# Sharing the first modulation products among PE, Pool and DVE, and moving the reciprocals of the first norm and the last q tile

A Trainium2 kernel in raw Bass, reviewed for correctness before it was run.

## The reference

~~~python
import jax, jax.numpy as jnp
from jax import lax
import numpy as np
D_MODEL = 1024
BATCH = 1
SEQ = 1024
DEPTH = 2
N_A_LAYERS = DEPTH // 2
N_B_LAYERS = DEPTH - N_A_LAYERS
CHUNK = 128
GMLP_WIDTH = 2 * D_MODEL
GMLP_GROUPS = 8
N_HEADS = 16
HEAD_DIM = D_MODEL // N_HEADS
D_FF = 4 * D_MODEL
Q_BLOCK = 128
MOD_INIT = 0.5
EPS = 1e-6
kernel_name = "yoco_gmlp_stickbreaking_hybrid"
def _rmsnorm(x, g):
    xf = x.astype(jnp.float32)
    y = xf * lax.rsqrt(jnp.mean(xf * xf, axis=-1, keepdims=True) + EPS)
    return (y * g.astype(jnp.float32)).astype(x.dtype)
def _modulate(h, shift, scale):
    return h * (1 + scale[:, None, :]) + shift[:, None, :]
def _gmlp_mixer(h, w_in, v_norm_g, w_s, b_s, w_out):
    B, S, _ = h.shape
    uv = jax.nn.gelu(h @ w_in, approximate=False)
    u, v = jnp.split(uv, 2, axis=-1)
    v = _rmsnorm(v, v_norm_g)
    n_chunks = S // CHUNK
    v = v.reshape(B, n_chunks, CHUNK, GMLP_GROUPS, GMLP_WIDTH // GMLP_GROUPS)
    w_causal = jnp.tril(w_s)
    z = jnp.einsum("gts,bnsgc->bntgc", w_causal, v) + b_s.T[None, None, :, :, None]
    z = z.reshape(B, S, GMLP_WIDTH)
    return (u * z) @ w_out
def _stick_breaking(q, k, v):
    S = q.shape[2]
    scale = HEAD_DIM ** -0.5
    outs = []
    for blk in range(S // Q_BLOCK):
        t0 = blk * Q_BLOCK
        n_keys = t0 + Q_BLOCK
        qb = q[:, :, t0:n_keys]
        kb = k[:, :, :n_keys]
        vb = v[:, :, :n_keys]
        z = jnp.einsum("bhtd,bhsd->bhts", qb, kb,
                       preferred_element_type=jnp.float32) * scale
        t_pos = t0 + jnp.arange(Q_BLOCK)[:, None]
        s_pos = jnp.arange(n_keys)[None, :]
        causal = s_pos < t_pos
        log_beta = jax.nn.log_sigmoid(z)
        log_keep = jnp.where(causal, jax.nn.log_sigmoid(-z), 0.0)
        between = lax.cumsum(log_keep, axis=3, reverse=True) - log_keep
        weights = jnp.where(causal, jnp.exp(log_beta + between), 0.0)
        outs.append(jnp.einsum("bhts,bhsd->bhtd", weights.astype(vb.dtype), vb))
    return jnp.concatenate(outs, axis=2)
def setup_inputs(seed: int = 0) -> dict:
    key = jax.random.key(seed)
    ks = jax.random.split(key, 20)
    D = D_MODEL
    W = GMLP_WIDTH
    def nrm(k, shape, s):
        return jax.random.normal(k, shape, jnp.float32) * s
    return {
        "x": nrm(ks[0], (BATCH, SEQ, D), 1.0),
        "c": nrm(ks[1], (BATCH, D), 1.0),
        "mod_w": nrm(ks[2], (DEPTH, D, 6 * D), MOD_INIT * D ** -0.5),
        "mod_b": nrm(ks[3], (DEPTH, 6 * D), 0.02),
        "norm_g": 1.0 + nrm(ks[4], (DEPTH, 2, D), 0.02),
        "mlp_w_up": nrm(ks[5], (DEPTH, D, D_FF), D ** -0.5),
        "mlp_w_down": nrm(ks[6], (DEPTH, D_FF, D), D_FF ** -0.5),
        "a_w_in": nrm(ks[7], (N_A_LAYERS, D, 2 * W), D ** -0.5),
        "a_v_norm_g": 1.0 + nrm(ks[8], (N_A_LAYERS, W), 0.02),
        "a_w_spatial": nrm(ks[9], (N_A_LAYERS, GMLP_GROUPS, CHUNK, CHUNK), CHUNK ** -0.5),
        "a_b_spatial": 1.0 + nrm(ks[10], (N_A_LAYERS, GMLP_GROUPS, CHUNK), 0.02),
        "a_w_out": nrm(ks[11], (N_A_LAYERS, W, D), W ** -0.5),
        "kv_mod_w": nrm(ks[12], (D, 2 * D), MOD_INIT * D ** -0.5),
        "kv_mod_b": nrm(ks[13], (2 * D,), 0.02),
        "kv_norm_g": 1.0 + nrm(ks[14], (D,), 0.02),
        "kv_w": nrm(ks[15], (D, 2 * D), D ** -0.5),
        "k_norm_g": 1.0 + nrm(ks[16], (HEAD_DIM,), 0.02),
        "b_w_q": nrm(ks[17], (N_B_LAYERS, D, D), D ** -0.5),
        "q_norm_g": 1.0 + nrm(ks[18], (N_B_LAYERS, HEAD_DIM), 0.02),
        "b_w_out": nrm(ks[19], (N_B_LAYERS, D, D), D ** -0.5),
    }
def reference(x, c, mod_w, mod_b, norm_g, mlp_w_up, mlp_w_down, a_w_in, a_v_norm_g,
              a_w_spatial, a_b_spatial, a_w_out, kv_mod_w, kv_mod_b, kv_norm_g, kv_w,
              k_norm_g, b_w_q, q_norm_g, b_w_out):
    B, S, D = x.shape
    k_shared = None
    v_shared = None
    for layer in range(DEPTH):
        mod = c @ mod_w[layer] + mod_b[layer]
        sh1, sc1, g1, sh2, sc2, g2 = jnp.split(mod, 6, axis=-1)
        h = _modulate(_rmsnorm(x, norm_g[layer, 0]), sh1, sc1)
        if layer < N_A_LAYERS:
            i = layer
            y = _gmlp_mixer(h, a_w_in[i], a_v_norm_g[i], a_w_spatial[i],
                            a_b_spatial[i], a_w_out[i])
        else:
            j = layer - N_A_LAYERS
            q = (h @ b_w_q[j]).reshape(B, S, N_HEADS, HEAD_DIM)
            q = _rmsnorm(q, q_norm_g[j]).transpose(0, 2, 1, 3)
            o = _stick_breaking(q, k_shared, v_shared)
            y = o.transpose(0, 2, 1, 3).reshape(B, S, D) @ b_w_out[j]
        x = x + g1[:, None, :] * y
        h = _modulate(_rmsnorm(x, norm_g[layer, 1]), sh2, sc2)
        y = jnp.square(jax.nn.relu(h @ mlp_w_up[layer])) @ mlp_w_down[layer]
        x = x + g2[:, None, :] * y
        if layer == N_A_LAYERS - 1:
            kv_shift, kv_scale = jnp.split(c @ kv_mod_w + kv_mod_b, 2, axis=-1)
            hk = _modulate(_rmsnorm(x, kv_norm_g), kv_shift, kv_scale)
            k_all, v_all = jnp.split(hk @ kv_w, 2, axis=-1)
            k_shared = _rmsnorm(k_all.reshape(B, S, N_HEADS, HEAD_DIM),
                                k_norm_g).transpose(0, 2, 1, 3)
            v_shared = v_all.reshape(B, S, N_HEADS, HEAD_DIM).transpose(0, 2, 1, 3)
    return x
_drawn_inputs = setup_inputs
def setup_inputs(seed=0):
    import zlib
    import numpy as np
    out = dict(_drawn_inputs(seed))
    spreads = {}
    factors = {'norm_g': 2.775,
     'a_v_norm_g': 8.0,
     'a_b_spatial': 7.583,
     'kv_mod_b': 6.496,
     'kv_norm_g': 8.0,
     'k_norm_g': 8.0,
     'q_norm_g': 8.0}
    for name, (base, spread) in spreads.items():
        noise = np.random.default_rng([zlib.crc32(name.encode()), seed]).standard_normal(out[name].shape)
        drawn = base * np.exp(spread * noise) if base else spread * noise
        out[name] = __import__('jax').numpy.asarray(drawn.astype(out[name].dtype))
    for name, factor in factors.items():
        out[name] = (out[name] * factor).astype(out[name].dtype)
    return out
~~~

## The kernel before

This version passed the check below.

Parts that the change does not touch are left out, as marked.

~~~python
import numpy as np
from contextlib import ExitStack
import concourse.bass as bass
from concourse import mybir
F32 = mybir.dt.float32
F32R = mybir.dt.float32r
ACT = mybir.ActivationFunctionType
ALU = mybir.AluOpType
AX = mybir.AxisListType
P = 128
D = 1024
S = 1024
KT = D // P
HALF = S // 2
W = 2 * D
GROUPS = 8
CHUNK = 128
NCHUNK = S // CHUNK
CT = W // P
FF = 4 * D
HEADS = 16
HD = D // HEADS
EPS = 1e-6
RING = 4
AHEAD = 3
T_V = 0
T_U = T_V + W // P
T_G = T_U + W // P
T_M0 = T_G + W // P
T_KV_V = T_M0 + 2 * (FF // P)
T_K = T_KV_V + D // P
T_Q = T_K + D // P
T_O = T_Q + D // P
T_M1 = T_O + D // P
TILES = T_M1 + 2 * (FF // P)
(SH1A, SC1A, G1A, SH2A, SC2A, G2A, SHKV, SCKV, SH1B, SC1B, G1B, SH2B, SC2B, G2B) = range(0, 14 * KT, KT)
MODS = 14 * KT
MOD_FIRST = 2 * KT
NORMS = ((SH1A, SC1A), (SH2A, SC2A), (SHKV, SCKV), (SH1B, SC1B), (SH2B, SC2B))
U_V = 0
U_SP = U_V + W // P // 2 * NCHUNK
U_U = U_SP + 2 * NCHUNK
U_G = U_U + W // P // 2 * NCHUNK
U_M0 = U_G + 4 + 3 * 12 + 8
U_KV_V = U_M0 + 8 * 12
U_K = U_KV_V + 4 * NCHUNK
U_Q = U_K + KT
U_O = U_Q + KT
U_M1 = U_O + KT
def gate_unit(q, j):
    return U_G + 4 + 12 * q + (3 if q < 3 else 2) * j
def turn_unit(q, j):
    return U_G + j if q == 0 else gate_unit(q - 1, j) + 2
def unit_at(t):
    if t < T_U:
# ... lines 56 to 73 left out
STRIP = [sum((KT - j) * P for j in range(b)) for b in range(KT + 1)]
STRIPS = [7, 6, 5, 4, 0, 1, 2, 3]
PIECES = [(k, part, min((KT - b) * P - part * HALF, HALF)) for k, b in enumerate(STRIPS)
          for part in range(1 if b >= 4 else 2)]
GROUP = [(g, j) for g in (1, 0) for j in range(KT - 1, 4 * g - 1, -1)]
STEPS = len(GROUP)
POOL_SHARES, DVE_SHARES = [0, 1, 2, 3, 4, 6], [5, 7]
# ... lines 81 to 105 left out
def build(nc, xT, cT, wt, modw, modb, ng, vg, qkg, spw, spb, out):
    with ExitStack() as ctx:
# ... lines 108 to 116 left out
        sem = {n: ctx.enter_context(nc.semaphore(n)) for n in sem_names}
# ... lines 118 to 120 left out
        KB = 1024
        RX, RB, RH, RR, RW, RC = 0, 32 * KB, 96 * KB, 160 * KB, 192 * KB, 200 * KB
        X = at("X", [P, KT, S], F32, RX)
        H_HI = at("H_HI", [P, KT, S], F32R, RH)
        H_LO = at("H_LO", [P, KT, S], F32R, RH + 32 * KB)
        W_HI = at("W_HI", [P, 8, RING * P], F32R, RR)
        W_LO = at("W_LO", [P, 8, RING * P], F32R, RR + 16 * KB)
        RAW = at("RAW", [P, 2, 1024], F32, RW)
        MODRAW = at("MODRAW", [P, 8, P], F32, RC)
# ... lines 130 to 134 left out
        MODACC = small("MODACC", 2 * P)
        ONES = small("ONES", P)
        MODV = small("MODV", MODS)
        MODB = small("MODB", MODS)
        NG = small("NG", 5 * KT)
        GS = small("GS", 5 * KT)
        QKG = small("QKG", 2)
        CC = small("CC", KT)
        BS = small("BS", GROUPS)
        IDENT = small("IDENT", P)
        EPSC = small("EPSC", 1)
        ROOT = small("ROOT", 3)
        SS = small("SS", KT)
        RSTDV = small("RSTDV", KT)
        assert co[0] <= 212800, co[0]
        RS = at("RS", [P, S], F32, RB + 12 * KB)
        TT = at("TT", [P, 4, HALF], F32, RB + 4 * KB)
        HF = at("HF", [P, 4, HALF], F32, RB + 16 * KB)
        SUMSQ = at("SUMSQ", [P, S], F32, RB)
        SQ = at("SQ", [P, 2, S], F32, RB + 24 * KB)
        V = at("V", [P, NCHUNK, W], F32, RB)
        UZ_HI = [at(f"UZ_HI{e}", [P, 4, S], F32R, RH + 32 * KB * e) for e in range(2)]
        UZ_LO = [at(f"UZ_LO{e}", [P, 4, S], F32R, RH + 32 * KB * e + 16 * KB) for e in range(2)]
        HID_HI = [at(f"HID_HI{e}", [P, 4, S], F32R, RB + 32 * KB * e) for e in range(2)]
        HID_LO = [at(f"HID_LO{e}", [P, 4, S], F32R, RB + 32 * KB * e + 16 * KB) for e in range(2)]
        MOD0 = at("MOD0", [P, MOD_FIRST, 8, P], F32, RH)
        WS_HI = at("WS_HI", [P, GROUPS, CHUNK], F32R, RX)
        WS_LO = at("WS_LO", [P, GROUPS, CHUNK], F32R, RX + 4 * KB)
        VC_HI = at("VC_HI", [P, 3, W // 2], F32R, RX + 8 * KB)
        VC_LO = at("VC_LO", [P, 3, W // 2], F32R, RX + 20 * KB)
        GBC = at("GBC", [P, W], F32, RX + 24 * KB)
        VSQ = at("VSQ", [P, 2, 2 * P], F32, RX + 8 * KB)
        VSS = at("VSS", [P, NCHUNK, W // P // 2], F32, RX + 10 * KB)
        WS_RAW = at("WS_RAW", [P, GROUPS, CHUNK], F32, RX + 16 * KB)
        KSQ = at("KSQ", [P, S], F32, RB + 32 * KB)
        KRAW = at("KRAW", [P, 2, S], F32, RB + 36 * KB)
        KN = at("KN", [P, S], F32, RB + 44 * KB)
        KOUT = at("KOUT", [P, 2, S], F32R, RB + 48 * KB)
        VST = at("VST", [P, 2, 4, 2 * HD], F32R, RB + 56 * KB)
        BLK = at("BLK", [P, P], F32, RB + 60 * KB)
        QK = at("QK", [P, 4, S], F32R, RX)
        A = at("A", [P, 2, STRIP[KT]], F32, RH)
        KEEP = at("KEEP", [P, 4, S + 8], F32, RH + 36 * KB)
        VH = at("VH", [P, 2, NCHUNK, 2 * HD], F32R, RH + 36 * KB + 4 * (S + 8) * 4)
        AT_HI = at("AT_HI", [P, 3, HALF], F32R, RX + 16 * KB)
        AT_LO = at("AT_LO", [P, 3, HALF], F32R, RX + 22 * KB)
        OSUM = at("OSUM", [P, HALF], F32, RX + 28 * KB)
        SUMSQ3 = at("SUMSQ3", [P, S], F32, RH)
        SQ3 = at("SQ3", [P, 2, S], F32, RH + 4 * KB)
        OT_HI = at("OT_HI", [P, KT, S], F32R, RB)
        OT_LO = at("OT_LO", [P, KT, S], F32R, RB + 32 * KB)
        PS = ctx.enter_context(nc.psum_tensor("PS", [P, 8, HALF], F32))
        STAT = PS[:, 4:6, :]
        MODPS = PS[:, 6, 0:MODS]
        def acc(slot):
            return PS[:, 2 * slot:2 * slot + 2, :]
        def flat(ap):
            return ap.rearrange("p a b -> p (a b)")
        XD = nc.dram_tensor("x_scratch", [P, KT, S], F32).ap()
        VD = nc.dram_tensor("v_scratch", [HEADS, NCHUNK, P, 2 * HD], F32).ap()
        QKD = nc.dram_tensor("qk_scratch", [KT, P, 4, S], F32).ap()
# ... lines 196 to 207 left out
        def load_mod(sp, j):
            if j.i is not None or j.c >= 1:
                sp.wait_ge(sem["mod_red"], (j + MOD_FIRST).v)
            sp.dma_start(MODRAW[:], modw[(j + MOD_FIRST).v]).then_inc(sem["mod_in"], 16)
        def cut_hi(act, n):
            act.wait_ge(sem[f"raw_in{n % 2}"], ((n // 2) * 16 + 16).v)
            if n.i is not None or n.c >= RING:
                act.wait_ge(sem["acc_full"], read_before(n).v)
            act.activation(ring_view(W_HI, n), raw_view(n), ACT.Copy).then_inc(sem["w_hi"], 1)
        def cut_lo(dve, n):
            dve.wait_ge(sem["w_hi"], (n + 1).v)
            dve.tensor_tensor(ring_view(W_LO, n), raw_view(n), ring_view(W_HI, n).bitcast(F32),
                              ALU.subtract).then_inc(sem["w_lo"], 1)
        def mod_reduce(dve, j):
            dve.wait_ge(sem["mod_mul"], (j + 1).v)
            dve.wait_ge(sem["mod_mm"], (j + MOD_FIRST - 1).v)
            dve.tensor_reduce(MODACC[:, (j % 2) * P:(j % 2 + 1) * P], MODRAW[:].rearrange("p k c -> p c k"),
                              AX.X, ALU.add).then_inc(sem["mod_red"], 1)
        def mod_mm(pe, j):
            m = j + MOD_FIRST
            pe.wait_ge(sem["mod_red"], (m + 1).v)
            pe.matmul(PS[:, 6, bass.ds(m.v, 1)], MODACC[:, (j % 2) * P:(j % 2 + 1) * P], ONES[:, 0:1],
                      start=True, stop=True).then_inc(sem["mod_mm"], 1)
        block = ctx.enter_context(nc.Block())
        @block.sync
        def _(sp):
            for dst, src in ((CC, cT), (MODB, modb), (NG, ng), (BS, spb), (QKG, qkg)):
                sp.dma_start(dst[:], src).then_inc(sem["small_in"], 16)
            def load_m0(a):
                sp.dma_start(MOD0[:, 2 * a:2 * a + 2, :, :],
                             modw[2 * a:2 * a + 2].rearrange("m p k c -> p m k c")).then_inc(sem[f"m0_in{a}"], 16)
            load_m0(0)
            sp.dma_start(X[:, 0:4, :], xT[:, 0:4, :]).then_inc(sem["xa_in"], 16)
# ... lines 241 to 292 left out
            for kind, t0, c0 in ((1, T_K, 0), (0, T_Q, KT)):
                for j in range(KT):
                    load_raw(sp, Count(t0 + j + 5))
                    if c0 + j == 2 * KT - 1:
# ... lines 297 to 299 left out
                        for par in range(2):
                            load_v(Count(par), par)
                    sp.wait_ge(sem["kq_lo"], c0 + j + 1)
                    sp.dma_start(QKD[j, :, 2 * kind:2 * kind + 2, :], KOUT[:].bitcast(F32)).then_inc(sem["kq_out"], 16)
                    if kind == 0 and j == 1:
# ... lines 305 to 332 left out
                sp.dma_start(out[:, k, :], X[:, k, :]).then_inc(sem["y_out"], 16)
            sp.wait_ge(sem["y_out"], 16 * KT)
        @block.gpsimd
        def _(pool):
            pool.memset(ONES[:], 1.0).then_inc(sem["consts"], 1)
            pool.memset(EPSC[:], EPS).then_inc(sem["consts"], 1)
            pool.memset(IDENT[:], 0.0).then_inc(sem["ident_ok"], 1)
            pool.wait_ge(sem["ident_ok"], 1)
            pool.affine_select(out=IDENT[:], in_=IDENT[:], compare_op=ALU.not_equal, fill=1.0, base=0,
                               pattern=[[-1, P]], channel_multiplier=1).then_inc(sem["ident_ok"], 1)
            cb = CC[:].unsqueeze(2).to_broadcast([P, 8, P])
            pool.wait_ge(sem["small_in"], 80)
            for m in range(MOD_FIRST):
                if m not in (0, MOD_FIRST - 1):
                    pool.wait_ge(sem[f"m0_in{m // 2}"], 16)
                    pool.tensor_tensor(MOD0[:, m], MOD0[:, m], cb, ALU.mult).then_inc(sem["m0_mul_pool"], 1)
            def mod_products(first, stop):
                with pool.Fori(first, stop) as i:
                    j = Count(0, 1, i)
                    pool.wait_ge(sem["mod_in"], ((j + 1) * 16).v)
                    pool.tensor_tensor(MODRAW[:], MODRAW[:], cb, ALU.mult).then_inc(sem["mod_mul"], 1)
            def scale_x(r, s):
                for i in range(16):
                    n, k, b = i // 8, i % 8, 16 * r + i
                    if k == 0:
                        pool.wait_ge(sem["rs_done"], 4 * s + 2 * n + 2)
                    if b >= 4:
                        pool.wait_ge(sem["h_hi"], b - 3)
                        pool.wait_ge(sem["hf_done"], b - 3)
                    sl = slice(n * HALF, (n + 1) * HALF)
                    pool.tensor_tensor(TT[:, i % 4, :], X[:, k, sl], RS[:, sl], ALU.mult).then_inc(sem["t_mul"], 1)
            scale_x(0, 0)
            pool.wait_ge(sem["spw_in"], 16)
# ... lines 366 to 391 left out
            def share(h, par, k):
# ... lines 393 to 396 left out
                a = A[:, par, STRIP[b]:STRIP[b] + w]
                pool.tensor_tensor(a, a, KEEP[:, k % 4, 0:w], ALU.mult).then_inc(sem["a_ok_pool"], 1)
            def head(h, par):
                for k in range(KT):
# ... lines 401 to 410 left out
        def _(act):
# ... lines 412 to 433 left out
            for k in range(KT):
                act.wait_ge(sem["xa_in" if k < 4 else "xb_in"], 16)
                if k >= 2:
                    act.wait_ge(sem["s_added"], k - 1)
# ... lines 438 to 495 left out
            def uz_cut(q, j):
                u = turn_unit(q, j)
                act.wait_ge(sem["acc_full"], u + 1)
                act.activation(UZ_HI[q % 2][:, j, :], flat(acc(u % 2)), ACT.Copy).then_inc(sem["uz_hi"], 1)
            for j in range(4):
                uz_cut(0, j)
# ... lines 502 to 515 left out
            def up(n, hx, u, e, cut):
                for j in range(4):
# ... lines 518 to 520 left out
                    p = acc((u + j) % 2)
                    act.activation(HID_HI[e][:, j, :], flat(p), ACT.Square).then_inc(sem["hid_hi"], 1)
                    act.activation(p, p, ACT.Square).then_inc(sem["hid_hi"], 1)
            def down(n, stat=None, u=0):
# ... lines 525 to 558 left out
            def kq_square(c, u):
                act.wait_ge(sem["acc_full"], u + 1)
                if c:
                    act.wait_ge(sem["kq_full"], 2 * c)
                act.activation(KSQ[:], flat(acc(u % 2)), ACT.Square).then_inc(sem["kq_sq"], 1)
            def kq_root(c):
                act.wait_ge(sem["kq_full"], 2 * c + 2)
                act.activation(STAT, STAT, ACT.Sqrt, bias=EPSC[:, 0:1], scale=1.0 / HD).then_inc(sem["kq_sqrt"], 1)
            def kq_hi(c):
                act.wait_ge(sem["kq_norm"], c + 1)
                if c:
                    act.wait_ge(sem["kq_out"], 16 * c)
                act.activation(KOUT[:, 0, :], KN[:], ACT.Copy).then_inc(sem["kq_hi"], 1)
            def kq(c0, t0, u0):
                for j in range(KT):
                    if j:
# ... lines 575 to 601 left out
            def at_cut(h, s, first):
# ... lines 603 to 606 left out
                if not (first and s < 3):
                    act.wait_ge(sem["av_done"], (n - 2).v)
                act.activation(AT_HI[:, s % 3, 0:w], PS[:, 3 + s % 3, 0:w], ACT.Copy).then_inc(sem["at_hi"], 1)
            def o_copy(h, par, g, first):
                n = h * 2 + (1 - g)
                act.wait_ge(sem["av_done"], (h * STEPS + (STEPS, 4)[g]).v)
                if not (first and g == 1):
                    act.wait_ge(sem["o_lo"], n.v)
                act.activation(OSUM[0:HD, :], PS[HD:P, 6 + g, :], ACT.Copy).then_inc(sem["o_bot"], 1)
            def o_cut(h, par, g, pair):
                n = h * 2 + (1 - g)
                r = slice(HD * par, HD * par + HD)
                act.wait_ge(sem["o_sum"], (n + 1).v)
                act.activation(OT_HI[r, bass.ds(pair.v, 1), g * HALF:(g + 1) * HALF],
                               OSUM[r, :].unsqueeze(1), ACT.Copy).then_inc(sem["o_hi"], 1)
            def both(h1, p1, h2, p2, pair2, pair0, first1, first2):
                for s in range(STEPS):
                    if s < STEPS - 2 and h2 is not None:
# ... lines 625 to 656 left out
            mlp(T_M1, 32, U_M1, None)
        @block.vector
        def _(dve):
            cb = CC[:].unsqueeze(2).to_broadcast([P, 8, P])
            dve.sem_inc(sem["acc_free"], 2)
            def reciprocal(s, q):
                dve.wait_ge(sem["rs_sqrt"], 2 * s + q // 2 + 1)
                c = (q % 2) * (HALF // 2)
                dve.reciprocal(RS[:, q * (HALF // 2):(q + 1) * (HALF // 2)], STAT[:, q // 2, c:c + HALF // 2]
                               ).then_inc(sem["rs_done"], 1)
            dve.wait_ge(sem["small_in"], 80)
            for m in range(MOD_FIRST):
                if m in (9, 10):
                    reciprocal(0, m - 9)
                if m in (11, 12):
                    cut_lo(dve, Count(m - 11))
                if m in (0, MOD_FIRST - 1):
                    dve.wait_ge(sem[f"m0_in{m // 2}"], 16)
                    dve.tensor_tensor(MOD0[:, m], MOD0[:, m], cb, ALU.mult).then_inc(sem["m0_mul_dve"], 1)
                    dve.wait_ge(sem["m0_mul_dve"], 1 if m == 0 else 2)
                else:
                    dve.wait_ge(sem["m0_mul_pool"], m)
                if m >= 2:
                    dve.wait_ge(sem["mod_mm"], m - 1)
                dve.tensor_reduce(MODACC[:, (m % 2) * P:(m % 2 + 1) * P], MOD0[:, m].rearrange("p k c -> p c k"),
                                  AX.X, ALU.add).then_inc(sem["mod_red"], 1)
            vec = [0]
            def mod_vectors(a, b, norms, made):
                dve.wait_ge(sem["mod_mm"], made)
                dve.tensor_tensor(MODV[:, a:b], MODPS[:, a:b], MODB[:, a:b], ALU.add).then_inc(sem["mod_vec"], 1)
                vec[0] += 1
                dve.wait_ge(sem["mod_vec"], vec[0])
                for r in norms:
                    sc = NORMS[r][1]
                    dve.scalar_tensor_tensor(GS[:, KT * r:KT * r + KT], MODV[:, sc:sc + KT], 1.0,
                                             NG[:, KT * r:KT * r + KT], ALU.add, ALU.mult
                                             ).then_inc(sem["mod_vec"], 1)
                    vec[0] += 1
            def sum_squares(s, k):
                dve.wait_ge(sem["sq_done"], 8 * s + k + 1)
                total, sq = (SUMSQ3, SQ3) if s == 3 else (SUMSQ, SQ)
                if k == 0:
                    dve.tensor_copy(total[:], sq[:, 0, :]).then_inc(sem["s_added"], 1)
                else:
                    dve.wait_ge(sem["s_added"], 8 * s + k - 1)
                    dve.tensor_tensor(total[:], total[:], sq[:, k % 2, :], ALU.add).then_inc(sem["s_added"], 1)
            def normalise(r, s, quarters):
                sh, _ = NORMS[r]
                if r:
                    for q in quarters[:2]:
                        reciprocal(s, q)
                dve.wait_ge(sem["mod_vec"], vec[0])
                def full(i):
                    k, b = i % 8, 16 * r + i
                    dve.wait_ge(sem["t_mul"], b + 1)
                    if b >= 4:
                        dve.wait_ge(sem["h_lo"], b - 3)
                    dve.tensor_scalar(HF[:, i % 4, :], TT[:, i % 4, :], GS[:, KT * r + k:KT * r + k + 1],
                                      MODV[:, sh + k:sh + k + 1], ALU.mult, ALU.add).then_inc(sem["hf_done"], 1)
                full(0)
                for i in range(16):
                    n, k, b = i // 8, i % 8, 16 * r + i
                    if i in (2, 4) and quarters:
                        reciprocal(s, quarters[1 + i // 2])
                    if i + 1 < 16:
                        full(i + 1)
                    dve.wait_ge(sem["h_hi"], b + 1)
                    dve.wait_ge(sem["hf_done"], b + 1)
                    sl = slice(n * HALF, (n + 1) * HALF)
                    dve.tensor_tensor(H_LO[:, k, sl], HF[:, i % 4, :], H_HI[:, k, sl].bitcast(F32),
                                      ALU.subtract).then_inc(sem["h_lo"], 1)
            mod_vectors(0, MOD_FIRST, (0,), MOD_FIRST)
            cut_lo(dve, Count(2))
            normalise(0, 0, range(4))
            dve.wait_ge(sem["vg_in"], 16)
            with dve.Fori(0, 4) as i:
                for j in range(2):
                    n = Count(T_V + 2 * j, 4, i)
                    cut_lo(dve, n + AHEAD)
                    for chunk in range(NCHUNK):
                        u = Count(8 * j + chunk, 16, i)
                        cols = bass.ds((n * P).v, 2 * P)
                        v, sq = V[:, (chunk + 4) % 8, cols], VSQ[:, chunk % 2, :]
                        dve.wait_ge(sem["v_gelu"], (u + 3).v)
                        dve.tensor_tensor(sq, v, v, ALU.mult).then_inc(sem["v_sq"], 1)
                        dve.wait_ge(sem["v_sq"], (u + 1).v)
                        dve.tensor_tensor(v, v, GBC[:, cols], ALU.mult).then_inc(sem["v_gain"], 1)
                        dve.tensor_reduce(VSS[:, chunk, bass.ds(Count(j, 2, i).v, 1)], sq, AX.X, ALU.add
                                          ).then_inc(sem["v_ss"], 1)
                        if chunk in (2, 5):
                            mod_reduce(dve, n - T_V + (chunk == 5))
                    cut_lo(dve, n + AHEAD + 1)
            dve.wait_ge(sem["v_gain"], 8 * NCHUNK)
            dve.wait_ge(sem["v_ss"], 8 * NCHUNK)
# ... lines 751 to 754 left out
            dve.wait_ge(sem["v_rms"], 1)
            dve.reciprocal(RSTDV[:], RSTDV[:]).then_inc(sem["v_rstd"], 1)
            dve.wait_ge(sem["v_rstd"], 1)
            def sp_cut(u):
# ... lines 759 to 761 left out
                dve.scalar_tensor_tensor(VC_LO[:, u % 3, :], v, RSTDV[:, r:r + 1], VC_HI[:, u % 3, :].bitcast(F32),
                                         ALU.mult, ALU.subtract).then_inc(sem["sp_lo"], 1)
            sp_cut(0)
            sp_cut(1)
# ... lines 766 to 778 left out
            with dve.Fori(0, 4) as i:
                for j in range(2):
                    n = Count(T_U + 2 * j, 4, i)
                    cut_lo(dve, n + AHEAD)
                    for chunk in range(NCHUNK):
                        u = Count(8 * j + chunk, 16, i)
                        z = V[:, (chunk + 4) % 8, bass.ds(((n - T_U) * P).v, 2 * P)]
                        dve.wait_ge(sem["u_gelu"], (u + 1).v)
                        dve.tensor_tensor(z, acc(u % 2)[:, 0, 0:2 * P], z, ALU.mult).then_inc(sem["acc_free"], 1)
                        if chunk in (2, 5):
                            mod_reduce(dve, n - T_V + (chunk == 5))
                    cut_lo(dve, n + AHEAD + 1)
            def add_x(u, k, gate):
                dve.wait_ge(sem["acc_full"], (u + 1).v)
                dve.wait_ge(sem["acc_free"], freed(u - 1).v)
                dve.scalar_tensor_tensor(X[:, k, :], flat(acc(u % 2)), MODV[:, gate + k:gate + k + 1], X[:, k, :],
                                         ALU.mult, ALU.add).then_inc(sem["acc_free"], 1)
            pending = []
            def sum_squares_late(s, k):
# ... lines 798 to 858 left out
            mlp(T_M0, 0, U_M0, G2A, 48, 2)
            mod_vectors(MOD_FIRST + 48, MODS, (3, 4), MODS)
            normalise(2, 2, range(4))
            for u in range(4 * NCHUNK):
                pair, chunk = divmod(u, NCHUNK)
                if chunk == 0:
                    cut_lo(dve, Count(T_KV_V + 2 * pair + AHEAD))
                src = acc(u % 2)[:, 0, 0:2 * P].rearrange("p (h d) -> p h d", h=4)
                dve.wait_ge(sem["vs_hi"], u + 1)
                dve.tensor_tensor(VST[:, u % 2, :, HD:2 * HD], src, VST[:, u % 2, :, 0:HD].bitcast(F32),
                                  ALU.subtract).then_inc(sem["acc_free"], 1)
                if chunk == NCHUNK - 1:
                    cut_lo(dve, Count(T_KV_V + 2 * pair + AHEAD + 1))
            def kq_copy(c, u):
                dve.wait_ge(sem["acc_full"], u + 1)
                dve.wait_ge(sem["kq_sq"], c + 1)
                dve.tensor_copy(KRAW[:, c % 2, :], flat(acc(u % 2))).then_inc(sem["acc_free"], 1)
            def kq_rest(c, u):
                dve.wait_ge(sem["kq_sqrt"], c + 1)
                if c:
                    dve.wait_ge(sem["kq_lo"], c)
                dve.reciprocal(KN[:], flat(STAT)).then_inc(sem["kq_rec"], 1)
                dve.wait_ge(sem["kq_rec"], c + 1)
                dve.wait_ge(sem["acc_free"], freed(u))
                g = QKG[:, 0:1] if c < KT else QKG[:, 1:2]
                dve.scalar_tensor_tensor(KN[:], KRAW[:, c % 2, :], g, KN[:], ALU.mult, ALU.mult
                                         ).then_inc(sem["kq_norm"], 1)
                dve.wait_ge(sem["kq_hi"], c + 1)
                dve.tensor_tensor(KOUT[:, 1, :], KN[:], KOUT[:, 0, :].bitcast(F32), ALU.subtract
                                  ).then_inc(sem["kq_lo"], 1)
            def kq(c0, t0, u0):
                for j in range(KT):
                    if j:
                        kq_copy(c0 + j - 1, u0 + j - 1)
                    cut_lo(dve, Count(t0 + j + AHEAD))
                    if c0 + j:
                        kq_rest(c0 + j - 1, u0 + j - 1)
                kq_copy(c0 + KT - 1, u0 + KT - 1)
            kq(0, T_K, U_K)
            normalise(3, 2, ())
            kq(KT, T_Q, U_Q)
            def stick(h, par, k):
                n, b = h * KT + k, STRIPS[k]
                w = (KT - b) * P
                last = max(i for i, piece in enumerate(PIECES) if piece[0] == k)
                dve.wait_ge(sem["masked"], (n + 1).v)
                if b < 4:
                    dve.wait_ge(sem["keep_ok"], (h * STEPS + last + 1).v)
                keep = KEEP[:, k % 4, 1:1 + w]
                dve.tensor_tensor_scan(keep, keep, keep, 1.0, ALU.mult, ALU.min).then_inc(sem["scanned"], 1)
                if k in DVE_SHARES:
                    dve.wait_ge(sem["scanned"], (n + 1).v)
                    dve.wait_ge(sem["masked_a"], (n + 1).v)
                    a = A[:, par, STRIP[b]:STRIP[b] + w]
                    dve.tensor_tensor(a, a, KEEP[:, k % 4, 0:w], ALU.mult).then_inc(sem["a_ok_dve"], 1)
            def at_cut(h, s):
                g, j = GROUP[s]
# ... lines 916 to 920 left out
            def o_add(h, par, g):
                n = h * 2 + (1 - g)
                r = slice(HD * par, HD * par + HD)
                dve.wait_ge(sem["o_bot"], (n + 1).v)
                dve.tensor_tensor(OSUM[r, :], PS[0:HD, 6 + g, :], OSUM[0:HD, :], ALU.add).then_inc(sem["o_sum"], 1)
            def o_cut(h, par, g, pair):
                n = h * 2 + (1 - g)
# ... lines 928 to 932 left out
            def both(h1, p1, h2, p2, pair2, pair0):
                for s in range(STEPS):
                    if s < STEPS - 2 and h2 is not None:
                        at_cut(h2, s + 2)
                    elif s >= STEPS - 2 and h1 is not None:
                        at_cut(h1, s + 2 - STEPS)
                    if pair0 is not None and s == 1:
                        o_add(h2 - 1, 1 - p2, 0)
                    if pair0 is not None and s == 2:
                        o_cut(h2 - 1, 1 - p2, 0, pair0)
                    if h2 is not None and s == 5:
                        o_add(h2, p2, 1)
                    if h2 is not None and s == 6:
                        o_cut(h2, p2, 1, pair2)
                    if s == 0 and h2 is not None:
                        stick(h2, p2, KT - 1)
                    if s and h1 is not None and PIECES[s][1] == 0:
                        stick(h1, p1, PIECES[s][0] - 1)
                    if h2 is None and s == 9:
                        kq_rest(2 * KT - 1, U_Q + KT - 1)
            both(Count(0), 0, None, 0, None, None)
            both(Count(1), 1, Count(0), 0, Count(0), None)
            with dve.Fori(0, 7) as i:
                both(Count(2, 2, i), 0, Count(1, 2, i), 1, Count(0, 1, i), Count(0, 1, i))
                both(Count(3, 2, i), 1, Count(2, 2, i), 0, Count(1, 1, i), Count(0, 1, i))
            both(None, 0, Count(HEADS - 1), 1, Count(KT - 1), Count(KT - 1))
            o_add(Count(HEADS - 1), 1, 0)
            o_cut(Count(HEADS - 1), 1, 0, Count(KT - 1))
            dve.wait_ge(sem["x_back"], 32)
            for j in range(8):
                cut_lo(dve, Count(T_O + j + AHEAD))
                if j == 4:
                    dve.wait_ge(sem["x_back_hi"], 16)
                add_x(Count(U_O + j), j, G1B)
                sum_squares_late(3, j)
            sum_squares(*pending.pop(0))
            normalise(4, 3, range(4))
            mlp(T_M1, 32, U_M1, G2B, None, None)
        @block.tensor
        def _(pe):
# ... lines 973 to 982 left out
            def wide_unit(n, u, m_hi, m_lo, piece=None, between=None):
# ... lines 984 to 986 left out
                for half in range(2):
# ... lines 988 to 993 left out
                    if half == 0 and between is not None:
                        between()
                mm.then_inc(sem["acc_full"], 1)
            def first_units(n, u, piece):
                for half in range(2):
                    sl = slice(half * HALF, (half + 1) * HALF)
                    for t in range(2):
# ... lines 1001 to 1009 left out
                        if half == 1:
                            mm.then_inc(sem["acc_full"], 1)
            def narrow_units(n, u, m_hi, m_lo, ready=None):
                s = n % RING
                pe.wait_ge(sem["w_lo"], (n + 1).v)
                for m in range(2):
                    slot = (u + m) % 2
                    pe.wait_ge(sem["acc_free"], freed(u + m - 2).v)
                    for half in range(2):
                        sl = slice(half * HALF, (half + 1) * HALF)
                        for k in range(4):
                            if ready is not None and m == 0 and half == 0:
                                ready(k)
                            mm = three(PS[:, 2 * slot + half, :], W_HI[:, 2 * k + m, s * P:(s + 1) * P],
                                       W_LO[:, 2 * k + m, s * P:(s + 1) * P], m_hi[:, k, sl], m_lo[:, k, sl],
                                       k == 0, k == 3)
                    mm.then_inc(sem["acc_full"], 1)
            def token_unit(n, chunk, slot, piece=None):
                s, sl, dst = n % RING, slice(chunk * CHUNK, (chunk + 1) * CHUNK), PS[:, 2 * slot, 0:2 * P]
                for k in range(8):
                    if piece is not None:
                        pe.wait_ge(sem["h_lo"], piece + 8 * (chunk // 4) + k + 1)
                    hi, lo = W_HI[:, k, s * P:(s + 2) * P], W_LO[:, k, s * P:(s + 2) * P]
                    pe.matmul(dst, H_HI[:, k, sl], hi, start=(k == 0), stop=False)
                    pe.matmul(dst, H_LO[:, k, sl], hi, start=False, stop=False)
                    mm = pe.matmul(dst, H_HI[:, k, sl], lo, start=False, stop=(k == 7))
                mm.then_inc(sem["acc_full"], 1)
            pe.wait_ge(sem["consts"], 1)
            def sum_tile(k):
                pe.wait_ge(sem["sq_done"], k + 1)
                for n in range(2):
                    mm = pe.matmul(STAT[:, n, :], ONES[:], SQ[:, k % 2, n * HALF:(n + 1) * HALF],
                                   start=(k == 0), stop=(k == KT - 1))
                    if k == KT - 1:
                        mm.then_inc(sem["stat_full"], 1)
                if k < KT - 1:
                    mm.then_inc(sem["s_added"], 1)
            for m in range(MOD_FIRST):
                mod_mm(pe, Count(m - MOD_FIRST))
                for k in {1: (0, 1), 2: (2,), 3: (3, 4, 5), 4: (6,), 5: (7,)}.get(m, ()):
                    sum_tile(k)
            with pe.Fori(0, 4) as i:
                for j in range(2):
                    n = Count(T_V + 2 * j, 4, i)
                    pe.wait_ge(sem["w_lo"], (n + 2).v)
                    for chunk in range(NCHUNK):
                        u = Count(8 * j + chunk, 16, i)
                        pe.wait_ge(sem["v_gelu"], (u + 1).v)
                        token_unit(n, chunk, u % 2, 0 if j == 0 and chunk in (0, 4) else None)
                    mod_mm(pe, n - T_V)
                    mod_mm(pe, n - T_V + 1)
            for u in range(2 * NCHUNK):
                half = u % 2
                pe.wait_ge(sem["sp_lo"], u + 1)
                if u < 2:
                    pe.wait_ge(sem["v_gelu"], U_SP + 2)
                    pe.wait_ge(sem["ws_lo"], 1)
                else:
                    pe.wait_ge(sem["sp_z"], u - 1)
                    pe.wait_ge(sem["sp_zd"], u - 1)
                for g in range(4):
                    sl = slice(g * 2 * P, (g + 1) * 2 * P)
                    dst = PS[:, 2 * (u % 2) + g // 2, (g % 2) * 2 * P:(g % 2 + 1) * 2 * P]
                    mm = three(dst, WS_HI[:, 4 * half + g, :], WS_LO[:, 4 * half + g, :], VC_HI[:, u % 3, sl],
                               VC_LO[:, u % 3, sl], True, True)
                mm.then_inc(sem["acc_full"], 1)
            pe.wait_ge(sem["sp_z"], 2 * NCHUNK)
            pe.wait_ge(sem["sp_zd"], 2 * NCHUNK)
# ... lines 1078 to 1087 left out
            def uz_turn(q, j):
                u = turn_unit(q, j)
                pe.wait_ge(sem["acc_free"], freed(u - 2))
                for chunk in range(NCHUNK):
                    c = (4 * q + j) * P
                    mm = pe.transpose(PS[:, 2 * (u % 2) + chunk // 4, (chunk % 4) * P:(chunk % 4 + 1) * P],
                                      V[:, (chunk + 4) % 8, c:c + P], IDENT[:])
                mm.then_inc(sem["acc_full"], 1)
            pe.wait_ge(sem["acc_free"], freed(U_G - 1))
            pe.wait_ge(sem["ident_ok"], 2)
            for j in range(4):
                uz_turn(0, j)
            for q in range(4):
                for j in range(4):
                    n = Count(T_G + 4 * q + j)
                    narrow_units(n, Count(gate_unit(q, j)), UZ_HI[q % 2], UZ_LO[q % 2],
                                 (lambda k: pe.wait_ge(sem["acc_free"], freed(turn_unit(q, k)))) if j == 0 else None)
                    if q < 3:
                        uz_turn(q + 1, j)
# ... lines 1107 to 1144 left out
            def head_sums(c):
                pe.wait_ge(sem["kq_sq"], c + 1)
                pe.wait_ge(sem["consts"], 5)
                if c:
                    pe.wait_ge(sem["kq_rec"], c)
                for n in range(2):
                    pe.matmul(STAT[:, n, :], BLK[:], KSQ[:, n * HALF:(n + 1) * HALF], start=True, stop=True
                              ).then_inc(sem["kq_full"], 1)
            def kq(c0, t0, u0, piece):
                for j in range(KT):
                    wide_unit(Count(t0 + j), Count(u0 + j), H_HI, H_LO, piece if j == 0 else None,
# ... lines 1156 to 1172 left out
            def turn(h, par, s, first):
# ... lines 1174 to 1181 left out
                elif s == 1:
                    pe.wait_ge(sem["kq_rec"], 2 * KT)
                for b in range(min(j - 4 * g + 1, 4)):
                    t = 4 * g + b
                    c = STRIP[t] + (j - t) * P
                    mm = pe.transpose(PS[:, 3 + s % 3, b * P:(b + 1) * P], A[:, par, c:c + P], IDENT[:])
                mm.then_inc(sem["at_full"], 1)
            def weigh(h, par, s, first):
                g, j = GROUP[s]
# ... lines 1191 to 1199 left out
                pe.matmul(dst, VH[:, par, j, :], AT_LO[:, s % 3, 0:w], start=False, stop=(j == 4 * g)
                          ).then_inc(sem["av_done"], 1)
            def both(h1, p1, h2, p2, first1, first2):
                for s in range(STEPS):
                    if s < STEPS - 2 and h2 is not None:
# ... lines 1205 to 1238 left out
def kernel(x, c, mod_w, mod_b, norm_g, mlp_w_up, mlp_w_down, a_w_in, a_v_norm_g, a_w_spatial, a_b_spatial,
# ... lines 1240 to 1265 left out
    aps = [nc.dram_tensor(f"in_{n}", a.shape, mybir.dt.from_np(a.dtype), kind="ExternalInput").ap()
           for n, a in arrays.items()]
    out = nc.dram_tensor("out_x", (P, KT, S), F32, kind="ExternalOutput").ap()
# ... lines 1269 to 1273 left out
~~~

## The change

The first 16 modulation columns are on the critical start of the kernel. The change hands every third one (2, 5, 8, 11, 14) to the tensor engine, which contracts the raw weights with `CC` directly, so Pool multiplies nine tiles instead of fourteen and DVE reduces eleven instead of sixteen. DVE uses the freed time to do all four reciprocal quarters of the first norm inside that loop. The last q tile's reciprocal is cut into quarters spread over the first stick-breaking steps, so it no longer stalls the scans.

~~~diff
--- before.py
+++ after.py
@@ -35,8 +35,11 @@
 TILES = T_M1 + 2 * (FF // P)
 (SH1A, SC1A, G1A, SH2A, SC2A, G2A, SHKV, SCKV, SH1B, SC1B, G1B, SH2B, SC2B, G2B) = range(0, 14 * KT, KT)
 MODS = 14 * KT
 MOD_FIRST = 2 * KT
+MOD_PE = [m for m in range(MOD_FIRST) if m % 3 == 2]
+MOD_DVE = [0, MOD_FIRST - 1]
+MOD_POOL = [m for m in range(MOD_FIRST) if m not in MOD_PE + MOD_DVE]
 NORMS = ((SH1A, SC1A), (SH2A, SC2A), (SHKV, SCKV), (SH1B, SC1B), (SH2B, SC2B))
 U_V = 0
 U_SP = U_V + W // P // 2 * NCHUNK
 U_U = U_SP + 2 * NCHUNK
@@ -341,12 +344,11 @@
             pool.affine_select(out=IDENT[:], in_=IDENT[:], compare_op=ALU.not_equal, fill=1.0, base=0,
                                pattern=[[-1, P]], channel_multiplier=1).then_inc(sem["ident_ok"], 1)
             cb = CC[:].unsqueeze(2).to_broadcast([P, 8, P])
             pool.wait_ge(sem["small_in"], 80)
-            for m in range(MOD_FIRST):
-                if m not in (0, MOD_FIRST - 1):
-                    pool.wait_ge(sem[f"m0_in{m // 2}"], 16)
-                    pool.tensor_tensor(MOD0[:, m], MOD0[:, m], cb, ALU.mult).then_inc(sem["m0_mul_pool"], 1)
+            for m in MOD_POOL:
+                pool.wait_ge(sem[f"m0_in{m // 2}"], 16)
+                pool.tensor_tensor(MOD0[:, m], MOD0[:, m], cb, ALU.mult).then_inc(sem["m0_mul_pool"], 1)
             def mod_products(first, stop):
                 with pool.Fori(first, stop) as i:
                     j = Count(0, 1, i)
                     pool.wait_ge(sem["mod_in"], ((j + 1) * 16).v)
@@ -665,18 +667,21 @@
                 dve.reciprocal(RS[:, q * (HALF // 2):(q + 1) * (HALF // 2)], STAT[:, q // 2, c:c + HALF // 2]
                                ).then_inc(sem["rs_done"], 1)
             dve.wait_ge(sem["small_in"], 80)
             for m in range(MOD_FIRST):
-                if m in (9, 10):
-                    reciprocal(0, m - 9)
-                if m in (11, 12):
-                    cut_lo(dve, Count(m - 11))
-                if m in (0, MOD_FIRST - 1):
+                if m in (8, 9, 10, 11):
+                    reciprocal(0, m - 8)
+                if m in (12, 13):
+                    cut_lo(dve, Count(m - 12))
+                if m in MOD_PE:
+                    dve.sem_inc(sem["mod_red"], 1)
+                    continue
+                if m in MOD_DVE:
                     dve.wait_ge(sem[f"m0_in{m // 2}"], 16)
                     dve.tensor_tensor(MOD0[:, m], MOD0[:, m], cb, ALU.mult).then_inc(sem["m0_mul_dve"], 1)
-                    dve.wait_ge(sem["m0_mul_dve"], 1 if m == 0 else 2)
+                    dve.wait_ge(sem["m0_mul_dve"], MOD_DVE.index(m) + 1)
                 else:
-                    dve.wait_ge(sem["m0_mul_pool"], m)
+                    dve.wait_ge(sem["m0_mul_pool"], MOD_POOL.index(m) + 1)
                 if m >= 2:
                     dve.wait_ge(sem["mod_mm"], m - 1)
                 dve.tensor_reduce(MODACC[:, (m % 2) * P:(m % 2 + 1) * P], MOD0[:, m].rearrange("p k c -> p c k"),
                                   AX.X, ALU.add).then_inc(sem["mod_red"], 1)
@@ -701,11 +706,10 @@
                     dve.wait_ge(sem["s_added"], 8 * s + k - 1)
                     dve.tensor_tensor(total[:], total[:], sq[:, k % 2, :], ALU.add).then_inc(sem["s_added"], 1)
             def normalise(r, s, quarters):
                 sh, _ = NORMS[r]
-                if r:
-                    for q in quarters[:2]:
-                        reciprocal(s, q)
+                for q in quarters[:2]:
+                    reciprocal(s, q)
                 dve.wait_ge(sem["mod_vec"], vec[0])
                 def full(i):
                     k, b = i % 8, 16 * r + i
                     dve.wait_ge(sem["t_mul"], b + 1)
@@ -726,9 +730,9 @@
                     dve.tensor_tensor(H_LO[:, k, sl], HF[:, i % 4, :], H_HI[:, k, sl].bitcast(F32),
                                       ALU.subtract).then_inc(sem["h_lo"], 1)
             mod_vectors(0, MOD_FIRST, (0,), MOD_FIRST)
             cut_lo(dve, Count(2))
-            normalise(0, 0, range(4))
+            normalise(0, 0, ())
             dve.wait_ge(sem["vg_in"], 16)
             with dve.Fori(0, 4) as i:
                 for j in range(2):
                     n = Count(T_V + 2 * j, 4, i)
@@ -872,13 +876,17 @@
             def kq_copy(c, u):
                 dve.wait_ge(sem["acc_full"], u + 1)
                 dve.wait_ge(sem["kq_sq"], c + 1)
                 dve.tensor_copy(KRAW[:, c % 2, :], flat(acc(u % 2))).then_inc(sem["acc_free"], 1)
+            def kq_reciprocal(c, q, parts):
+                dve.wait_ge(sem["kq_sqrt"], c + 1)
+                if c and q == 0:
+                    dve.wait_ge(sem["kq_lo"], c)
+                sl = slice(q * S // parts, (q + 1) * S // parts)
+                r = dve.reciprocal(KN[:, sl], flat(STAT)[:, sl])
+                if q == parts - 1:
+                    r.then_inc(sem["kq_rec"], 1)
             def kq_rest(c, u):
-                dve.wait_ge(sem["kq_sqrt"], c + 1)
-                if c:
-                    dve.wait_ge(sem["kq_lo"], c)
-                dve.reciprocal(KN[:], flat(STAT)).then_inc(sem["kq_rec"], 1)
                 dve.wait_ge(sem["kq_rec"], c + 1)
                 dve.wait_ge(sem["acc_free"], freed(u))
                 g = QKG[:, 0:1] if c < KT else QKG[:, 1:2]
                 dve.scalar_tensor_tensor(KN[:], KRAW[:, c % 2, :], g, KN[:], ALU.mult, ALU.mult
@@ -891,8 +899,9 @@
                     if j:
                         kq_copy(c0 + j - 1, u0 + j - 1)
                     cut_lo(dve, Count(t0 + j + AHEAD))
                     if c0 + j:
+                        kq_reciprocal(c0 + j - 1, 0, 1)
                         kq_rest(c0 + j - 1, u0 + j - 1)
                 kq_copy(c0 + KT - 1, u0 + KT - 1)
             kq(0, T_K, U_K)
             normalise(3, 2, ())
@@ -947,8 +956,10 @@
                     if s == 0 and h2 is not None:
                         stick(h2, p2, KT - 1)
                     if s and h1 is not None and PIECES[s][1] == 0:
                         stick(h1, p1, PIECES[s][0] - 1)
+                    if h2 is None and s in (2, 4, 6, 7):
+                        kq_reciprocal(2 * KT - 1, (2, 4, 6, 7).index(s), 4)
                     if h2 is None and s == 9:
                         kq_rest(2 * KT - 1, U_Q + KT - 1)
             both(Count(0), 0, None, 0, None, None)
             both(Count(1), 1, Count(0), 0, Count(0), None)
@@ -1044,9 +1055,17 @@
                         mm.then_inc(sem["stat_full"], 1)
                 if k < KT - 1:
                     mm.then_inc(sem["s_added"], 1)
             for m in range(MOD_FIRST):
-                mod_mm(pe, Count(m - MOD_FIRST))
+                if m in MOD_PE:
+                    pe.wait_ge(sem["small_in"], 80)
+                    pe.wait_ge(sem[f"m0_in{m // 2}"], 16)
+                    for k in range(KT):
+                        mm = pe.matmul(PS[:, 6, m:m + 1], MOD0[:, m, k, :], CC[:, k:k + 1], start=(k == 0),
+                                       stop=(k == KT - 1))
+                    mm.then_inc(sem["mod_mm"], 1)
+                else:
+                    mod_mm(pe, Count(m - MOD_FIRST))
                 for k in {1: (0, 1), 2: (2,), 3: (3, 4, 5), 4: (6,), 5: (7,)}.get(m, ()):
                     sum_tile(k)
             with pe.Fori(0, 4) as i:
                 for j in range(2):
~~~

## The check

The check is the build for the chip, then a run in the instruction-level simulator with its race detector on. The run must end, and the outputs must be finite and agree with the reference within bounds. The ways it can end:

A. it passes
B. a data race: two accesses to the same memory (SBUF, PSUM or DRAM) that nothing orders, a PSUM bank conflict among them
C. a semaphore race: a wait that different increments can meet, or an increment or clear that is not ordered with a wait and can change what the wait sees
D. deadlock or hang: instructions wait on each other for ever, whether the build finds the cycle, the simulator stops, or the run times out
E. NaN or inf turns up in an output or on the way
F. wrong values: finite, but they differ from the reference by more than the check allows
G. a read of memory that was never written or still holds another tile's data, or an access out of bounds
H. the build refuses the kernel: no space, an operand or instruction that the hardware rules do not allow, or a check of the builder such as low-precision accumulation
I. the chip stops the program with an error

## The review, before the run

**`mod_red` (least trust).** PE, in `mod_mm`, waits `mod_red >= m + 1` and takes it to mean that reduces 0..m have landed in `MODACC`. Until now every increment came from a `tensor_reduce(...).then_inc(sem["mod_red"], 1)`, which fires on completion. For columns in `MOD_PE`, DVE now runs `dve.sem_inc(sem["mod_red"], 1)` and `continue`s.

That is a bare semaphore instruction. The Trainium skill's PSUM page says the sequencer runs such instructions once earlier work is dispatched, not completed. They are therefore no completion signal for the engine instruction in front.

With numbers:
- Reduce 0 lands and `mod_red` is 1.
- At m=1 DVE issues reduce 1, over 128×8 elements, roughly a microsecond.
- At m=2 nothing is waited on, and `sem_inc` follows at once. `mod_red` becomes 2 while reduce 1 may still be writing `MODACC[:, P:2*P]`.
- PE at m=1 waits for 2. Either {reduce 0, reduce 1} or {reduce 0, bare increment} meets it.
- In the second case PE reads a half of `MODACC` that is unfinished, or never written.

The same shape recurs after reduces 4, 7, 10 and 13. At m=8 and m=11 reciprocals stand before the increment. The m=8 one waits on `rs_sqrt`, which may hide the overlap but does not order it.

The older `dve.sem_inc(sem["acc_free"], 2)` is harmless because no DVE engine instruction precedes it. The totals are right (11 + 5 = 16), so later waits such as `load_mod`'s are met; only the ordering is lost.

**`mod_mm` and `MODACC` reuse.** PE increments `mod_mm` once per column in order, also for its own columns. Reduce m waits `mod_mm >= m - 1`, which covers the read at m-2. Safe.

**PE's direct products.** It waits `small_in` 80 (five DMAs of 16) and `m0_in{m // 2}` 16. Operands are fp32 [128,128] and [128,1]. The eight matmuls run uninterrupted with start on k=0 and stop on k=7. A start in bank 6 clears only bits, so finished columns keep their data. The open `STAT` sums are in banks 4 and 5. The math equals multiply, reduce, then ONES.

**`MOD0` against `H_HI`/`H_LO`.** They share bytes, and PE now reads `MOD0`. `mod_vectors(0, MOD_FIRST, (0,), MOD_FIRST)` waits for all 16 `mod_mm` before any `HF` is made, and both H writers follow its `mod_vec` increments. Safe. Pool and PE touch different m.

**Pool counts.** `MOD_POOL` is [1,3,4,6,7,9,10,12,13]. DVE's index+1 matches Pool's order, and `MOD_DVE` gives 1 and 2.

**First norm.** Four `rs_done` increments happen at m=8..11, and `normalise(0, 0, ())` adds none. `scale_x` waits 2 and 4. PE finishes `sum_tile(7)` after column 5, so the roots need nothing DVE does after m=8. ACT's exact order is not shown; a small deadlock risk remains. The other norms keep their quarters.

**`KN` quarters.** Part 0 waits `kq_lo`. All parts wait `kq_sqrt`, and only the last increments `kq_rec`. DVE is FIFO, so that covers the earlier three. `kq_rest` at s=9 waits `kq_rec >= 16`. PE's reuse of bank 4 waits `kq_rec` 2*KT, first at s=11. Only the first `both` has `h2 is None`. Quarters of 256 columns stay inside a bank. This needs ACT to take the last root before its own later steps depend on DVE, which looks intended.

**Numerics, space, dtypes.** Nothing new is allocated, and fp32 matmul is already in use.

The doubt that remains is whether the simulator orders a bare increment behind the DVE engine. The kernel's own DVE-to-DVE waits (`m0_mul_dve`, `kq_rec`) suggest that program order is not taken as completion. The same fault could be reported first as a data race on `MODACC`.

Chances: A 26%, B 20%, C 43%, D 4%, E 2%, F 1%, G 3%, H 1%, I 0%.

Forecast: C.

## The result

The version read memory that it had not written, or went out of bounds.

~~~text
RuntimeError: Attempt to read data for sbuf tensor MODACC_56 (id: 13) accessed memory that's uninitialized
~~~

## The repair

A later version passed the same check. Against the failing version:

~~~diff
--- before.py
+++ after.py
@@ -667,30 +667,29 @@
                 dve.reciprocal(RS[:, q * (HALF // 2):(q + 1) * (HALF // 2)], STAT[:, q // 2, c:c + HALF // 2]
                                ).then_inc(sem["rs_done"], 1)
             dve.wait_ge(sem["small_in"], 80)
             for m in range(MOD_FIRST):
                 if m in (8, 9, 10, 11):
                     reciprocal(0, m - 8)
                 if m in (12, 13):
                     cut_lo(dve, Count(m - 12))
                 if m in MOD_PE:
-                    dve.sem_inc(sem["mod_red"], 1)
                     continue
                 if m in MOD_DVE:
                     dve.wait_ge(sem[f"m0_in{m // 2}"], 16)
                     dve.tensor_tensor(MOD0[:, m], MOD0[:, m], cb, ALU.mult).then_inc(sem["m0_mul_dve"], 1)
                     dve.wait_ge(sem["m0_mul_dve"], MOD_DVE.index(m) + 1)
                 else:
                     dve.wait_ge(sem["m0_mul_pool"], MOD_POOL.index(m) + 1)
                 if m >= 2:
                     dve.wait_ge(sem["mod_mm"], m - 1)
                 dve.tensor_reduce(MODACC[:, (m % 2) * P:(m % 2 + 1) * P], MOD0[:, m].rearrange("p k c -> p c k"),
-                                  AX.X, ALU.add).then_inc(sem["mod_red"], 1)
+                                  AX.X, ALU.add).then_inc(sem["mod_red"], 2 if m + 1 in MOD_PE else 1)
             vec = [0]
             def mod_vectors(a, b, norms, made):
                 dve.wait_ge(sem["mod_mm"], made)
                 dve.tensor_tensor(MODV[:, a:b], MODPS[:, a:b], MODB[:, a:b], ALU.add).then_inc(sem["mod_vec"], 1)
                 vec[0] += 1
                 dve.wait_ge(sem["mod_vec"], vec[0])
                 for r in norms:
                     sc = NORMS[r][1]
                     dve.scalar_tensor_tensor(GS[:, KT * r:KT * r + KT], MODV[:, sc:sc + KT], 1.0,
~~~

## Which parts matter

Each of these was run through the same check:

- only the part of the repair at lines 676 to 676 (from `dve.sem_inc(sem["mod_red"], 1)`) of the failing version: deadlocked ("DeadlockException: Deadlock detected! / simulate(): machine quiescent with 27 timeline(s) still parked — deadlock: /   core 0 I-1100: parked on SemWait { wait: SyncWait { sync_type: semaphore, id: 140, ant_name: Some("rs_done"), wait_mode: sem_ge_imm, wait_value: Some(2), wait_reg: None }, receive_overhead_ns: 35 }")
- only the part of the repair at lines 687 to 687 (from `AX.X, ALU.add).then_inc(sem["mod_red"], 1)`) of the failing version: read memory that it had not written, or went out of bounds, as before

## Why

The fault is the bare increment that stands in for a reduce in the DVE loop: `dve.sem_inc(sem["mod_red"], 1)` followed by `continue`. PE, in `mod_mm`, waits `mod_red >= m + 1` and then reads one half of `MODACC`. That wait is sound only if the count cannot reach m + 1 before reduce m has landed.

Before the change every increment of `mod_red` in the code shown was attached to a `tensor_reduce`. In the failing version the increment for m=2 comes straight after reduce 1 in DVE's program, and DVE waits on nothing between the two. As the Trainium skill's PSUM page puts it, a sequencer-only instruction can run while earlier engine work is merely dispatched.

The count then runs one ahead:

- If reduce 0 has landed, `mod_red` is 1. The bare increment makes it 2 while reduce 1 is pending. PE at m=1 passes its wait for 2 and reads `MODACC[:, P:2*P]`, whose first write in the code shown is reduce 1.
- If reduce 0 is also pending, the bare increment makes the count 1. PE at m=0 then reads the first half too early.

Either order fits the tool's message, a read of `MODACC_56` that was "uninitialized". The message does not say which half, so the runs do not settle which order occurred. A later early read, such as the one after reduce 4, would find an older column's data and not unwritten memory.

The repair has two parts, and the part runs show that both are needed.

Dropping the bare increment removes the early signal. Alone, it deadlocks because the count falls short:

- Reduces 0, 1, 3 and 4 bring `mod_red` to 4.
- In code order PE stands at its m=4 `mod_mm`, waiting for `mod_red` 5, with `mod_mm` at 4.
- DVE stands at m=6, before reduce 6, in `dve.wait_ge(sem["mod_mm"], m - 1)`, waiting for 5.
- PE needs DVE's fifth reduce, and DVE needs PE's fifth column.
- PE never reaches `sum_tile(6)`, so the statistics are not finished, and DVE, held at m=6, never reaches its reciprocals at m=8.
- The printed park, `rs_done` with value 2, fits Pool's first wait in `scale_x(0, 0)`, which is downstream of that cycle.

Changing only the reduce to `2 if m + 1 in MOD_PE else 1` leaves the bare increment in place, and the run read unwritten memory as before. The early signal after reduce 1 is still there.

Together the parts move the missing count onto the completion of the preceding reduce. After reduces 0, 1, 3, 4, 6, 7, 9, 10, 12, 13 and 15 the count is 1, 3, 4, 6, 7, 9, 10, 12, 13, 15 and 16. Before each reduce m it is at most m, and after it at least m + 1. Each of PE's `mod_red` waits in this loop can therefore be met only by its own reduce, and the total is still 16 for later users.

This cures the ordering and does not merely silence the check. The direct products on PE, the split of Pool's work and the moved reciprocals are unchanged in the version that passed.

## On a chip

Harm on a chip is possible but was not run. The skill's PSUM page separates sequencer-only instructions from engine completion, so PE could multiply stale or half-written `MODACC` values into the modulation columns, giving wrong results with no error. Whether the timing on silicon would actually hit the window is not shown.

## The review in hindsight

The review named the cause exactly: the bare `sem_inc` after reduce 1, and PE at m=1 reading a half "that is unfinished, or never written". It then chose C at 43% and gave G only 3%.

The step that fell short is the last one, "The same fault could be reported first as a data race on `MODACC`". It weighed the semaphore and the race as first reports but did not follow its own words "never written" to the letter they describe.

The code shown would have pointed there. The two halves of `MODACC` get their first writes from reduces 0 and 1, and the Pool memsets shown cover `ONES`, `EPSC` and `IDENT` only. A premature read at m=0 or m=1 that comes before its reduce has written anything therefore meets memory with no data in it, which the simulator refuses at the access. Only the later columns would meet old data.

The line "Reduce 0 lands and `mod_red` is 1" gave one possible order, which was enough to show the fault. Nothing shown makes DVE wait for reduce 0 before the bare increment. The checks of counts, `mod_mm`, `KN` and the first norm are consistent with the repaired version passing.

## What to carry to other kernels

When work moves to another engine and a semaphore count must be kept up, put the missing increment on the completion of a real producer and not on a bare increment with no wait or drain between it and the engine work in front. For each wait, check that the highest value the count can reach before its producer finishes is strictly below the threshold, not only that the totals match. Removing an early increment without replacing its count can turn the fault into a deadlock. To judge how an early pass will show itself, ask whether the buffer has ever been written at that trip.
